# A change to a kernel

A Trainium2 kernel in raw Bass. Each change is traced through the code before it is run; then its result is given, and at the end why.

## The inputs

From the reference program:

~~~python
D_MODEL = 1024
BATCH = 1
SEQ = 512
DEPTH = 2
CONF_WIDTH = 512
CONF_KERNEL = 31
SC_WIDTH = 512
SC_KERNEL = 3
MLA_HEADS = 8
QK_NOPE = 64
QK_ROPE = 32
V_HEAD = 64
Q_LORA = 384
KV_LORA = 256
MLA_WIDTH = MLA_HEADS * V_HEAD
ROPE_THETA = 10000.0
Q_BLOCK = 128
N_BRANCH = 3
LN_EPS = 1e-5
RMS_EPS = 1e-6
DEEPNORM_ALPHA = (2 * DEPTH) ** 0.25
DEEPNORM_BETA = (8 * DEPTH) ** -0.25
ADA_SCALE = 0.5
IN_SIZES = (2 * CONF_WIDTH, CONF_WIDTH, 3 * SC_WIDTH, SC_WIDTH, Q_LORA, KV_LORA, QK_ROPE, MLA_WIDTH, N_BRANCH * D_MODEL)
D_IN = 2 * CONF_WIDTH + CONF_WIDTH + 3 * SC_WIDTH + SC_WIDTH + Q_LORA + KV_LORA + QK_ROPE + MLA_WIDTH + N_BRANCH * D_MODEL
CTX_LEN = 256
GRID_W = 64
N_MIXERS = 2
EXPAND = 2
D_INNER = EXPAND * D_MODEL
MLSTM_HEADS = 4
MLSTM_HEAD_DIM = D_INNER // MLSTM_HEADS
CHUNK = 64
CONV_K = 3
FOURIER_GROUPS = 8
FOURIER_GROUP_DIM = D_INNER // FOURIER_GROUPS
N_MLSTM_LAYERS = (DEPTH + 1) // 2
N_FOURIER_LAYERS = DEPTH // 2
EPS = 1e-6
H = MLSTM_HEADS
def setup_inputs(seed=0):
    out = dict(first_inputs(seed))
    for name, value in second_inputs(seed + 1).items():
        if name != "x":
            out[name + "_2"] = value
    return out
def setup_inputs(seed=0):
    import zlib
    import numpy as np
    out = dict(_drawn_inputs(seed))
    spreads = {}
    factors = {'b_ada': 8.0,
     'conv_a_w': 2.808,
     'conv_a_b': 8.0,
     'ln_a_g': 8.0,
     'ln_a_b': 8.0,
     'q_norm_g': 8.0,
     'kv_norm_g': 8.0,
     'w_uq': 8.0,
     'w_ukv': 4.372,
     'w_c_out': 4.558,
     'm_conv_b_2': 3.446,
     'm_b_i_2': 8.0}
    for name, (base, spread) in spreads.items():
        noise = np.random.default_rng([zlib.crc32(name.encode()), seed]).standard_normal(out[name].shape)
        drawn = base * np.exp(spread * noise) if base else spread * noise
        out[name] = __import__('jax').numpy.asarray(drawn.astype(out[name].dtype))
    for name, factor in factors.items():
        out[name] = (out[name] * factor).astype(out[name].dtype)
    return out
~~~

## The kernel

This version passes the check below. Parts that the changes do not touch are left out, as marked.

~~~python
from contextlib import ExitStack
import numpy as np
import concourse.bass as bass
from concourse import mybir
F32 = mybir.dt.float32
F32R = mybir.dt.float32r
I32 = mybir.dt.int32
ACT = mybir.ActivationFunctionType
ALU = mybir.AluOpType
AX = mybir.AxisListType.X
D = 1024
KT = D // 128
S = 512
# ... lines 14 to 32 left out
FD = E2 // FG
HP = S // 2 + 2
EPS = 1e-6
BLK = 1024
RING = 3
Q_BANK = (0, 1, 4, 5)
KV_BANK = (3, 6)
U_TMP = (0, 1, 3)
ADA_PARTS = 3 * D // S
# ... lines 42 to 65 left out
NVEC = _at
class Count:
    def __init__(self, known):
        self.n, self.at, self.known = 0, {}, known
# ... lines 70 to 75 left out
    def also(self, *label):
        assert label not in self.at, label
        self.at[label] = self.n
    def when(self, *label):
        return self.known[label] if self.known is not None else 1
def program(nc, io, known):
    ctx = ExitStack()
    with ctx:
        base = (nc.sbuf_base + 63) // 64 * 64
        names = [0]
        def at(offset, shape, dtype=F32):
            names[0] += 1
            return nc.alloc_sbuf_tensor_at(f"t{names[0]}_{offset}", list(shape), dtype, offset=base + offset)
        def sem(name):
            return ctx.enter_context(nc.semaphore(name))
        KB = 1024
        R_H, R_U, R_W = 0, 16 * KB, 48 * KB
        R_ADA, R_L, R_B = 84 * KB, 92 * KB, 122 * KB
        R_T, R_Q, R_V, R_C = 138 * KB, 148 * KB, 180 * KB, 196 * KB
        T = 2 * KB
        x = at(R_H, [128, KT, S])
        uH, uL = at(R_U, [128, KT, S], F32R), at(R_U + 16 * KB, [128, KT, S], F32R)
        w_raw = [at(R_W + 4 * KB * i, [128, BLK]) for i in range(RING)]
        w_hi = [at(R_W + 4 * KB * (RING + i), [128, BLK], F32R) for i in range(RING)]
# ... lines 100 to 106 stand in the diff
        PA = TAPS_A - 1
        a_pad, a_acc = at(R_L, [128, NA, PA + S]), at(R_L + 5 * T, [128, NA, S])
        aH, aL = at(R_L + 9 * T, [128, NA, S], F32R), at(R_L, [128, NA, S], F32R)
# ... lines 110 to 112 left out
        tmp = [at(R_T + T * i, [128, S]) for i in range(5)]
# ... lines 114 to 121 left out
        rope = at(R_C, [128, S])
        ident, mask, ones = (at(R_C + T + 512 * i, [128, 128]) for i in range(3))
        vec = at(R_C + 2 * T, [128, NVEC])
# ... lines 125 to 127 left out
        c_act = at(o_small + 128, [128, KT, 4])
        c_t = at(o_small + 256, [128, KT, 4])
        ada = at(o_small + 384, [128, 5, 3 * KT])
        o_small += 384 + 480 + 32
        eps_ln, eps_rms = at(o_small, [128, 1]), at(o_small + 32, [128, 1])
        scale1 = at(o_small + 64, [128, 2, KT])
# ... lines 134 to 136 left out
        ada_acc = [[at(o + T * k, [128, S]) for k in range(2)] for o in (R_ADA + 2 * T, o_small)]
        o_small += 2 * T
        assert base + o_small <= nc.sbuf_usable_end, o_small
        banks = [ctx.enter_context(nc.psum_tensor(f"bank{i}", [128, 512], F32)) for i in range(8)]
        x_park = nc.dram_tensor("x_park", [KT, 128, S], F32, kind="Internal").ap()
        pe_done, act_done, dve_done = sem("pe_done"), sem("act_done"), sem("dve_done")
# ... lines 143 to 151 stand in the diff
        ctx_x = at(100 * KB, [128, KT, CTX])
        ctx_tmp = [at((108 + i) * KB, [128, CTX]) for i in range(5)]
        kH, kL = at(124 * KB, [128, NC, SEQ], F32R), at(136 * KB, [128, NC, SEQ], F32R)
# ... lines 155 to 200 left out
        ctx_landed, dft_landed, mask_landed = sem("ctx_landed"), sem("dft_landed"), sem("mask_landed")
        xm_parked, xc_parked = ([sem(f"{n}_parked{i}") for i in range(2)] for n in ("xm", "xc"))
        s_parked, xc_low = sem("s_parked"), sem("xc_low")
        xm_back, xc_back, s_back = sem("xm_back"), sem("xc_back"), sem("s_back")
# ... lines 205 to 221 left out
        cp, ca, cd = (Count(known and known[i]) for i in range(3))
        p, a, d = cp.mark, ca.mark, cd.mark
        P, A, Dn = cp.when, ca.when, cd.when
        def V(name, l=0, j=0, n=1):
            return vec[:, VEC[name, l] + j:VEC[name, l] + j + n]
# ... lines 227 to 240 left out
        ADA_PAIR = [[(1, 0, 1), (3, 1, 4)], [(2, 1, 2), (2, 2, 3)]]
        ADA_STEPS = sorted([*range(12), *range(0, 12, 3)])
        def ada_block(l, g, n):
# ... lines 244 to 260 stand in the diff
            def load_two_groups(i, l, ahead=2):
                for j in range(24):
                    load_block(i * 24 + (PER_LAYER * l + j), j % RING)
                    for n in range(16):
                        k = ada_block(l, j // 12, n)
                        if ADA_STEPS[n] == j % 12 and (l == 0 or n % 2) and (ahead or k < 96 + 14):
                            sp.wait_ge(ada_sums, i * 32 + (96 * l + 16 * (j // 12) + n + 1))
                            sp.dma_start(ada_raw[k % 2][:], io["w_ada"][i * (32 if l == 0 else 16) + (48 + k + 2)])\
                                .then_inc(ada_landed[k % 2], 16)
            for l in range(L1):
                groups = ADA_PARTS // 2 - (l == L1 - 1)
                with sp.Fori(0, groups) as i:
# ... lines 273 to 276 left out
                with sp.Fori(24, last // RING) as i:
# ... lines 278 to 280 left out
        def _(pool):
            def low_part(b, slot):
                pool.wait_ge(weights_hi, b + 1)
                pool.tensor_tensor(w_lo[slot][:], w_raw[slot][:], w_hi[slot][:].bitcast(F32),
# ... lines 285 to 300 left out
        def _(act):
            split = [0]
            def split_to(n):
                while split[0] < min(n, NBLOCKS):
                    b = split[0]
                    act.wait_ge(raw_landed[b % RING], 16 * (b // RING + 1))
                    if b >= RING:
                        act.wait_ge(pe_done, P("block", b - RING))
# ... lines 309 to 335 stand in the diff
                    .then_inc(act_done, a(l, "y", j))
            def u_high(l, j):
                act.wait_ge(dve_done, Dn(l, "u", j))
                if l and j == 0:
                    act.wait_ge(pe_done, P("block", B_Y(l - 1) + 35))
                act.activation(uH[:, j, :], tmp[U_TMP[j % 3]][:], ACT.Copy).then_inc(act_done, a(l, "uH", j))
            def norm_squares(tiles, js, cols, label, tmp=tmp, ready=None):
                for j in js:
                    if ready:
                        act.wait_ge(*ready(j))
                    if j >= 2:
                        act.wait_ge(pe_done, P(*label, "sq", j - 2))
                    act.activation(tmp[j % 2][:, 0:cols], tiles[:, j, :], ACT.Square).then_inc(act_done, a(*label, "sq", j))
# ... lines 349 to 352 left out
            def norm_high(hi, j, cols, shift, label, tmp=tmp):
                act.wait_ge(dve_done, Dn(*label, "scaled", j))
                act.activation(hi[:, j, :], tmp[3 + j % 2][:, 0:cols], ACT.Identity, bias=shift).then_inc(act_done, a(*label, "uH", j))
            for l in range(L1):
                for j in range(KT):
                    if l:
                        layer_out(l - 1, j)
# ... lines 360 to 366 stand in the diff
                    for j in range(KT):
                        act.dma_start(x_park[j], x[:, j, :]).then_inc(x_parked, 16)
                def evac(dst, bank, label, step, func=ACT.Copy, **kw):
# ... lines 370 to 388 left out
                for j in range(3):
                    act.wait_ge(dve_done, Dn(l, "qn", j))
                    act.activation(qnH[:, j, :], q_lat[:, j, :], ACT.Copy).then_inc(act_done, a(l, "qnH", j))
# ... lines 392 to 395 left out
                for h in range(HEADS):
                    evac(qf[0:NOPE, h, :], banks[Q_BANK[h % 4]][0:NOPE, :], (l, "q", h), None)
                    if h == 2:
                        for j in range(2):
                            act.wait_ge(dve_done, Dn(l, "kn", j))
                            act.activation(knH[:, j, :], kv_lat[:, j, :], ACT.Copy).then_inc(act_done, a(l, "knH", j))
# ... lines 402 to 421 left out
                def probs_unit():
# ... lines 423 to 428 left out
                    act.activation(prob_t[:, u % 2, 0:n], banks[5][:, 0:n], ACT.Copy).then_inc(act_done, a(l, "probs_t", u))
                    unit[0] += 1
                def o_turn(i):
# ... lines 432 to 434 left out
                    act.activation(o_t[:, :, i * 128:(i + 1) * 128], banks[5][:].rearrange("p (c q) -> p c q", c=NA),
                                   ACT.Copy).then_inc(act_done, a(l, "o_t", i))
# ... lines 437 to 462 left out
                for j in range(NA):
                    for k, name in enumerate(("xb", "gc", "gb", "bg")):
                        def mid(j=j, k=k, name=name):
                            act.wait_ge(pe_done, P(l, name, j))
                            if name == "xb":
                                if j:
                                    act.wait_ge(dve_done, Dn(l, "bc", j - 1))
                                act.activation(tmp[2][:], banks[k % 2][:], ACT.Copy).then_inc(act_done, a(l, "xb", j))
# ... lines 471 to 479 left out
                    act.activation(bH[:, j, :], tmp[1][:], ACT.Copy).then_inc(act_done, a(l, "bH", j))
# ... lines 481 to 490 left out
                for j in range(NA):
# ... lines 492 to 503 left out
                    act.activation(cH[:, j, :], tmp[1][:], ACT.Copy, scale=0.5).then_inc(act_done, a(l, "cH", j))
# ... lines 505 to 709 left out
            act.dma_start(mask_b[:], io["anticausal"]).then_inc(mask_landed, 16)
            for h in range(MH):
# ... lines 712 to 715 left out
                for k in range(2):
                    act.wait_ge(pe_done, P("g_row", h, k))
                    act.activation(g_row[:, k, CTX:], banks[4 + k][:], ACT.Copy).then_inc(act_done, a())
                    act.activation(g_row[:, k, 0:CTX], banks[2 + k][:, 0:CTX], ACT.Copy).then_inc(act_done, a("g_row", h, k))
# ... lines 720 to 731 left out
                def values(tiles):
                    for t in tiles:
# ... lines 734 to 736 left out
                        act.activation(vH[:, t, :], banks[V_BANK[t]][:], ACT.Copy).then_inc(act_done, a("vH", h, t))
# ... lines 738 to 746 left out
                def turned(i):
# ... lines 748 to 750 left out
                    act.activation(ptH[:, 0:CTX], banks[2][:, 0:CTX], ACT.Copy).then_inc(act_done, a())
                    act.activation(ptH[:, CTX:], banks[3][:], ACT.Copy).then_inc(act_done, a("ptH", h, i))
                def y_high(c):
# ... lines 754 to 756 left out
                    act.activation(yH[:, c, :], t2[2 + c % 2][:], ACT.Copy, scale=0.25).then_inc(act_done, a("yH", h, c))
# ... lines 758 to 785 left out
                else:
                    act.wait_ge(pe_done, P("h_t", h, NC - 1))
                    act.dma_start(d_raw[:], io["dft"]).then_inc(dft_landed, 16)
                for j in range(KT):
                    if h == MH - 1 and j == 4:
                        act.wait_ge(dft_landed, 16)
                        act.activation(dft1H[:].rearrange("p k c -> p (k c)"), d_raw[:, 0:512], ACT.Copy).then_inc(act_done, a())
                        act.activation(dft2H[:].rearrange("p k c -> p (k c)"), d_raw[:, 512:], ACT.Copy).then_inc(act_done, a("dftH"))
# ... lines 794 to 800 left out
            def fu_evac(g):
                for c in range(2):
# ... lines 803 to 805 left out
                    act.activation(f_uH[:, c, :], banks[c][:], ACT.Copy).then_inc(act_done, a("f_uH", g, c))
                    split_to(B_FU(g) + c + 1 + RING)
            def fy_evac(g):
                for t in range(4):
# ... lines 810 to 812 left out
                    act.activation(f_yH[:, t, :], banks[F_BANK[t % 3]][:, 0:256], ACT.Copy).then_inc(act_done, a("f_yH", g, t))
            def fz_evac(g):
# ... lines 815 to 817 left out
                act.activation(f_b[:], banks[5][:, 0:HP], ACT.Copy, scale=V("not_first")).then_inc(act_done, a("f_b", g))
# ... lines 819 to 824 left out
            def fy_high(g):
                for c in range(2):
                    act.wait_ge(dve_done, Dn("fy", g, c))
                    act.activation(fyH[:, 2 * g + c, :], f_s[c][:], ACT.Copy, scale=0.5).then_inc(act_done, a("fyH", g, c))
# ... lines 829 to 840 left out
            norm_squares(x, range(KT), S, ("nf",), (f_s[0], f_s[1], f_rstd), ready=lambda j: (dve_done, Dn("x3", j)))
            norm_std(S, KT, ("nf",), (f_s[0], f_s[1], f_rstd))
            for j in range(KT):
                act.wait_ge(dve_done, Dn("out", j))
                act.dma_start(io["out"][j], x[:, j, :]).then_inc(out_stored, 16)
            act.wait_ge(out_stored, 16 * KT)
        @block.vector
        def _(dve):
            def wd(*label):
                dve.wait_ge(dve_done, Dn(*label) if label else cd.n)
            def wa(*label):
                dve.wait_ge(act_done, A(*label))
            def wp(*label):
                dve.wait_ge(pe_done, P(*label))
            def low(dst, src, hi, *label):
                dve.tensor_tensor(dst, src, hi.bitcast(F32), ALU.subtract).then_inc(dve_done, d(*label))
            def twice_sigmoid_times(dst, tanh, by, *label):
                dve.scalar_tensor_tensor(dst, tanh, 1.0, by, ALU.add, ALU.mult).then_inc(dve_done, d(*label))
            def low_of(scale, dst, src, hi, *label):
                dve.scalar_tensor_tensor(dst, src, scale, hi.bitcast(F32), ALU.mult, ALU.subtract).then_inc(dve_done, d(*label))
            dve.memset(ones[:], 1.0).then_inc(dve_done, d())
            dve.memset(eps_ln[:], LN_EPS).then_inc(dve_done, d())
            dve.memset(eps_rms[:], RMS_EPS).then_inc(dve_done, d("consts"))
            wa("c_tanh")
# ... lines 865 to 876 stand in the diff
                    else:
                        wd()
                        dve.scalar_tensor_tensor(acc[:], src, c, acc[:], ALU.mult, ALU.add).then_inc(dve_done, d())
                cd.also("ada_first", part)
            def ada_out(row, bias, first, n, at=0):
                dve.tensor_tensor(ada[:, row, first:first + n], banks[7][:, at + first:at + first + n],
                                  V("b_ada", bias, first, n), ALU.add).then_inc(dve_done, d())
            made = [0]
            def products(block):
                l, at = divmod(block, PER_LAYER)
                while made[0] < 16 * ADA_PARTS * (l + 1):
                    g, n = divmod(made[0] - 16 * ADA_PARTS * l, 16)
                    if 12 * g + ADA_STEPS[n] > at:
                        break
                    k = ada_block(l, g, n)
                    which, tile = (n // 8, n % 8) if l == 0 else (n % 2, n // 2)
                    _, col, _ = ADA_PAIR[l][which]
# ... lines 894 to 900 stand in the diff
                        dve.scalar_tensor_tensor(acc[:], src[:], c, acc[:], ALU.mult, ALU.add).then_inc(ada_sums, 1)
                    made[0] += 1
            r_freq, r_phase, r_quarter, r_sign = (V("rope", 0, i)[64:128, :] for i in range(4))
            def scaled_vectors():
                for l in range(L1):
                    for name, n in (("conv_a_w", NA * TAPS_A), ("conv_b_w", NA * TAPS_B)):
                        dve.tensor_scalar(V(name, l, 0, n), V(name, l, 0, n), 0.5, None, ALU.mult).then_inc(dve_done, d())
                for name, n, by in (("m_conv_w", 16 * 9, 0.5), ("m_conv_b", 16, 0.5), ("m_skip", 16, 2.0)):
# ... lines 909 to 916 stand in the diff
                dve.tensor_scalar(turn, ang, 1.0 / (2.0 * np.pi), r_phase, ALU.mult, ALU.add).then_inc(dve_done, d())
                magic = 12582912.0
                for c in (magic, -magic):
                    wd()
                    dve.tensor_scalar(turn, turn, c, None, ALU.add).then_inc(dve_done, d())
                for c in TWO_PI_PARTS:
                    wd()
                    dve.scalar_tensor_tensor(ang, turn, -c, ang, ALU.mult, ALU.add).then_inc(dve_done, d())
                wd()
# ... lines 926 to 944 stand in the diff
                wd()
                dve.tensor_tensor(scale1[:, 1, :], scale1[:, 0, :], V("norm_g", 0, KT * g, KT), ALU.mult).then_inc(dve_done, d())
# ... lines 947 to 950 left out
            def norm_parts(tiles, hi, lo, js, cols, shift, label, tmp=tmp):
                def low_part(j):
                    wa(*label, "uH", j)
                    dve.scalar_tensor_tensor(lo[:, j, :], tmp[3 + j % 2][:, 0:cols], shift(j), hi[:, j, :].bitcast(F32),
                                             ALU.add, ALU.subtract).then_inc(dve_done, d(*label, "uL", j))
                for j in js:
                    if j >= 2:
                        wd(*label, "uL", j - 2)
                    dve.scalar_tensor_tensor(tmp[3 + j % 2][:, 0:cols], tiles[:, j, :], scale1[:, 1, j:j + 1], tmp[2][:, 0:cols],
                                             ALU.mult, ALU.mult).then_inc(dve_done, d(*label, "scaled", j))
                    if j > js[0]:
                        low_part(j - 1)
                low_part(js[-1])
# ... lines 964 to 975 stand in the diff
                        i = j - 1 if l else j
                        if i >= 3:
                            wd(l, "uL", i - 3)
                        if l:
# ... lines 980 to 988 stand in the diff
                    first_ada_part(4)
                    products(B_QL(l) + 2)
                    first_ada_part(5)
# ... lines 992 to 998 left out
                if l == 0:
                    dve.wait_ge(gate_taken, 2)
                    ada_out(0, 0, 2 * KT, KT)
                    cd.also("first_gate")
                for j in range(3):
                    wa(l, "qnH", j)
                    low(qnL[:, j, :], q_lat[:, j, :], qnH[:, j, :], l, "qnL", j)
                products(B_KR(l))
                def rotate(dst, bank, *label):
                    wd()
                    dve.tensor_tensor(tmp[3][64:96, :], bank[64:96, :], rope[64:96, :], ALU.mult).then_inc(dve_done, d())
                    dve.tensor_tensor(tmp[4][64:96, :], bank[96:128, :], rope[96:128, :], ALU.mult).then_inc(dve_done, d())
                    wd()
                    dve.tensor_tensor(dst, tmp[3][64:96, :], tmp[4][64:96, :], ALU.add).then_inc(dve_done, d(*label))
                wp(l, "k_rope")
                rotate(tmp[2][64:96, :], banks[1], l, "k_rope")
                products(B_UQ(l))
                for h in range(HEADS):
                    wp(l, "q", h)
# ... lines 1018 to 1039 left out
                def max_unit():
# ... lines 1041 to 1047 left out
                    dve.tensor_tensor(s[:, i * 128:(i + 1) * 128], s[:, i * 128:(i + 1) * 128], mask[:], ALU.add).then_inc(dve_done, d())
# ... lines 1049 to 1064 left out
                def conv_a(n):
                    while n and conv[0] < conv_ready[0] * TAPS_A:
                        j, k = conv[0] // TAPS_A, conv[0] % TAPS_A
                        src = a_pad[:, j, k:k + S]
                        if k == 0:
                            wd()
                            dve.tensor_scalar(a_acc[:, j, :], src, V("conv_a_w", l, j * TAPS_A), V("conv_a_b", l, j),
                                              ALU.mult, ALU.add).then_inc(dve_done, d(l, "tap", j, 0))
                        else:
                            wd(l, "tap", j, k - 1)
                            dve.scalar_tensor_tensor(a_acc[:, j, :], src, V("conv_a_w", l, j * TAPS_A + k), a_acc[:, j, :],
                                                     ALU.mult, ALU.add).then_inc(dve_done, d(l, "tap", j, k))
# ... lines 1077 to 1103 left out
                for j in range(NA):
                    units(8 + 4 * j, lambda: None)
                    def mid(j=j):
# ... lines 1107 to 1115 left out
                        for k in (1, 2):
                            wd()
                            dve.scalar_tensor_tensor(tmp[2][:], b_pad[:, k:k + S], w(k), tmp[2][:], ALU.mult, ALU.add).then_inc(dve_done, d())
# ... lines 1119 to 1157 left out
                wp(l, "a_mean")
                for j in range(NA):
                    dve.scalar_tensor_tensor(a_acc[:, j, :], banks[2][:], -1.0 / WA, a_acc[:, j, :], ALU.mult, ALU.add)\
# ... lines 1161 to 1176 left out
                for j in range(KT):
# ... lines 1178 to 1181 left out
                    if j % 2 == 0:
                        continue
                    for jj in (j - 1, j):
                        c = 3 * (jj % 2)
                        for k in range(3):
                            n = 3 * jj + k
                            wd()
                            wp(l, "yb", jj, k)
                            twice_sigmoid_times(sig[c + k][:], sig[c + k][:], banks[2 + n % 5][:], l, "gy", jj, k)
                        wd()
                        dve.tensor_tensor(sig[c][:], sig[c][:], sig[c + 1][:], ALU.add).then_inc(dve_done, d())
                        wd()
# ... lines 1194 to 1200 stand in the diff
                dve.wait_ge(x_back, 16 * KT * (l + 1))
                for j in range(KT):
                    wa(l, "wo", j)
                    dve.scalar_tensor_tensor(x[:, j, :], x_old[:, j, :], ALPHA, tmp[j % 2][:], ALU.mult, ALU.add)\
                        .then_inc(dve_done, d(l, "r", j))
                    if j:
                        wd()
                        dve.tensor_tensor(tmp[3][:], x[:, 0, :] if j == 1 else tmp[3][:], x[:, j, :], ALU.add).then_inc(dve_done, d(l, "r_sum", j))
                    if l == L1 - 1 and j == 6:
                        norm_scales(3, 0)
                        norm_recip(CTX, ("nc",), ctx_tmp)
                        norm_parts(ctx_x, cH2, cL2, range(KT), CTX, lambda i: ada[:, 3, i:i + 1], ("nc",), ctx_tmp)
                wp(l, "x_mean")
                for j in range(KT):
                    dve.scalar_tensor_tensor(x[:, j, :], banks[6][:], -1.0 / D, x[:, j, :], ALU.mult, ALU.add)\
# ... lines 1216 to 1224 left out
            norm_parts(x, uH, uL, range(KT), S, lambda j: ada[:, 2, j:j + 1], ("n0",))
# ... lines 1226 to 1229 left out
            def xm_parts(h, c):
                wa("xmH", h, c)
                low(xmL[:], xm_f[c % 2][:], xmH[:], "xmL", h, c)
            def conv(h, c, first=0, last=12):
                w = lambda k: V("m_conv_w", 0, 9 * (NC * h + c) + k)
                bias = V("m_conv_b", 0, NC * h + c)
                acc = c_acc[c % 2]
# ... lines 1237 to 1247 left out
                for out, src, k in order[first:last]:
                    if out is line and k == 3 or out is grid and k == 0:
                        dve.tensor_scalar(out, src, w(k), bias, ALU.mult, ALU.add).then_inc(dve_done, d())
                    else:
                        wd()
                        dve.scalar_tensor_tensor(out, src, w(k), out, ALU.mult, ALU.add).then_inc(dve_done, d())
# ... lines 1254 to 1305 left out
            for bank, lo, hi in ((banks[6], 0, CTX), (banks[7], CTX, SEQ)):
                wa("g_low", lo)
                dve.scalar_tensor_tensor(g_in[0:8, lo:hi], bank[0:8, 0:hi - lo], V("m_b_i")[0:8, :], g_in[0:8, lo:hi],
                                         ALU.add, ALU.add).then_inc(dve_done, d())
                dve.scalar_tensor_tensor(g_z[0:8, lo:hi], bank[32:40, 0:hi - lo], V("m_b_f")[32:40, :], g_z[32:40, lo:hi],
                                         ALU.add, ALU.add).then_inc(dve_done, d())
# ... lines 1312 to 1321 left out
            for k in range(2):
# ... lines 1323 to 1334 left out
                dve.tensor_tensor(g_m[k][0:8, :], g_F[k][0:8, :], g_M[k][0:8, :], ALU.add).then_inc(dve_done, d())
# ... lines 1336 to 1343 left out
            def diag(h, i):
# ... lines 1345 to 1347 left out
                for k, m in enumerate((mask, mask_b)):
                    dve.tensor_tensor(w_dir[:, k, d0:d0 + 128], g_row[:, k, d0:d0 + 128], m[:], ALU.add).then_inc(dve_done, d())
                cd.also("w_diag", h, i)
            def weigh(h, i):
# ... lines 1352 to 1355 left out
                for n, (k, lo, hi) in enumerate(((0, 0, d1), (1, 0, CTX), (1, d0, SEQ))):
                    dve.tensor_tensor_reduce(w_dir[:, k, lo:hi], w_dir[:, k, lo:hi], s_t[:, i, lo:hi], 1.0, 0.0,
                                             ALU.mult, ALU.add, den[:, n:n + 1]).then_inc(dve_done, d())
# ... lines 1359 to 1379 left out
            for h in range(MH):
# ... lines 1381 to 1409 left out
                def head_out(c):
# ... lines 1411 to 1416 left out
                    dve.tensor_tensor(t, t, y_b[:, c, :], ALU.add).then_inc(dve_done, d("y", h, c))
# ... lines 1418 to 1452 left out
                for j in range(KT):
# ... lines 1454 to 1458 left out
                    dve.scalar_tensor_tensor(x[:, j, :], banks[W_BANK[j % 4]][:], ada[:, 2, 2 * KT + j:2 * KT + j + 1], x[:, j, :],
                                             ALU.mult, ALU.add).then_inc(dve_done, d("x2", h, j))
# ... lines 1461 to 1472 left out
            def fz_parts(g):
# ... lines 1474 to 1477 left out
                dve.tensor_tensor(f_t[:, 1, 0:n], banks[4][:, 0:n], f_b[:, 0:n], ALU.add).then_inc(dve_done, d())
# ... lines 1479 to 1502 left out
            for j in range(KT):
                wp("f_out", j)
                dve.scalar_tensor_tensor(x[:, j, :], banks[j % 2][:], ada[:, 4, 2 * KT + j:2 * KT + j + 1], x[:, j, :],
                                         ALU.mult, ALU.add).then_inc(dve_done, d("x3", j))
# ... lines 1507 to 1513 left out
        def _(pe):
            def product(out, wh, wl, xh, xl, start, stop):
                pe.matmul(out, wh, xh, start=start, stop=False)
                pe.matmul(out, wh, xl, start=False, stop=False)
                return pe.matmul(out, wl, xh, start=False, stop=stop)
# ... lines 1519 to 1521 left out
            def chunk(out, tiles, label, ends=()):
                for n, (b, s, xh, xl) in enumerate(tiles):
                    if n == 0 or b != tiles[n - 1][0]:
                        pe.wait_ge(weights_lo, b + 1)
                    wh, wl = w_at(b, s)
                    mm = product(out, wh, wl, xh, xl, n == 0, n == len(tiles) - 1)
                    if b in ends and n + 1 < len(tiles) and tiles[n + 1][0] != b:
                        mm.then_inc(pe_done, p("block", b))
                mm.then_inc(pe_done, p(*label))
                if tiles[-1][0] in ends:
                    cp.also("block", tiles[-1][0])
                for b in ends:
# ... lines 1534 to 1541 stand in the diff
                            pe.wait_ge(weights_lo, b + n + 1)
                        wh, wl = w_at(b + n, k)
                        mm = product(bank[:], wh, wl, xh[:, k, :], xl[:, k, :], k == 0, k == KT - 1)
                        if k == KT - 1:
                            mm.then_inc(pe_done, p(*labels[n]))
                            cp.also("block", b + n)
            def ada_columns(part, sums, taken):
                for which, acc in enumerate(sums):
                    for j in range(4):
                        o = 24 * which + 4 * part + j
# ... lines 1552 to 1558 stand in the diff
                l, n = divmod(b, PER_LAYER)
                if l < L1 and n % 12 == 3 and 12 < n < 12 * ADA_PARTS + 12:
                    g = 6 * l + n // 12 - 1
                    pe.wait_ge(ada_sums, 16 * (g + 1))
                    if n == 15:
                        pe.wait_ge(dve_done, Dn("ada_out", 0) if l else Dn("first_gate"))
                    ada_columns(g % ADA_PARTS, ada_acc[g % 2], ada_taken)
            def sum_rows(bank, tile, n, j, label):
                pe.matmul(bank[:], ones[:], tile, start=(j == 0), stop=(j == n - 1)).then_inc(pe_done, p(*label))
            def context_tile(c):
                b = AB["x", 0, c]
                pe.wait_ge(dve_done, Dn("nc", "uL", KT - 1))
                pe.wait_ge(weights_lo, b + 1)
                for k in range(KT):
                    product(banks[2 + c][:, 0:CTX], *w_at(b, k), cH2[:, k, :], cL2[:, k, :], k == 0, k == KT - 1)
            def norm_sums(js, cols, label, tmp=tmp, bank=3):
                for j in js:
# ... lines 1576 to 1602 stand in the diff
                    gate_columns(4)
                for j in range(3):
                    pe.wait_ge(act_done, A(l, "q_lat_sq", j))
# ... lines 1606 to 1617 left out
                for h in range(HEADS):
# ... lines 1619 to 1624 left out
                    tiles = [(B_UQ(l) + (3 * h + k) // 8, (3 * h + k) % 8, qnH[:, k, :], qnL[:, k, :]) for k in range(3)]
                    ends = [B_UQ(l) + i for i in range(3) if 3 * h <= 8 * i + 7 < 3 * h + 3]
                    chunk(banks[Q_BANK[h % 4]][:], tiles, (l, "q", h), ends)
# ... lines 1628 to 1635 left out
                for t in range(4):
                    pe.wait_ge(act_done, A(l, "v", t - 2) if t >= 2 else A(l, "k", 6 + t))
                    for k in range(2):
                        vh, vl = (w[(b + k) % RING][:].rearrange("p (h c) -> p h c", h=HEADS)[:, :, NOPE:] for w in (w_hi, w_lo))
                        xh, xl = knH[:, k, t * 128:(t + 1) * 128], knL[:, k, t * 128:(t + 1) * 128]
# ... lines 1641 to 1764 left out
                for q in range(4):
# ... lines 1766 to 1769 left out
                    for c in range(2):
                        jj = 2 * q + c
                        for k in range(3):
# ... lines 1773 to 1781 left out
                            b, half = B_Y(l) + 9 * q + 6 + (3 * c + k) // 2, (3 * c + k) % 2
                            xh, xl = ((aH, aL), (bH, bL), (cH, cL))[k]
# ... lines 1784 to 1939 left out
            for h in range(MH):
# ... lines 1941 to 1951 left out
                def turn(i):
# ... lines 1953 to 2078 left out
def layer_blocks(g, l):
# ... lines 2080 to 2082 left out
    part = {n: w[:, off[i]:off[i + 1]] for i, n in enumerate(("a", "ag", "b", "bg", "q", "kv", "kr", "cg", "mg"))}
# ... lines 2084 to 2110 left out
def vectors_of(g):
# ... lines 2112 to 2134 left out
    rope = np.zeros((128, 4), np.float32)
    rope[64:, 0] = np.tile(inv, 4)
# ... lines 2137 to 2178 left out
def second_layout(g):
    c, k = np.arange(FD)[:, None], np.arange(128)[None, :]
    ang = 2 * np.pi * (c * k % FD) / FD
# ... lines 2182 to 2185 left out
    ang = 2 * np.pi * (n * q % S) / S
# ... lines 2187 to 2194 left out
def layout(inputs):
    g = {k: np.asarray(v) for k, v in inputs.items()}
    vectors = vectors_of(g)
    blocks = [b for l in range(L1) for b in layer_blocks(g, l)]
    blocks += second_blocks(g)
    ada = [w.reshape(KT, 128, ADA_PARTS, S).transpose(2, 0, 1, 3) for w in (*g["w_ada"], *g["w_ada_2"])]
    ada = np.concatenate([a.reshape(-1, 128, S) for a in (ada[0], np.stack([ada[1], ada[3]], axis=1), ada[2])])
# ... lines 2202 to 2214 left out
def kernel(**inputs):
# ... lines 2216 to 2218 left out
    def build(known):
        nc = bacc.Bacc("TRN2", target_bir_lowering=False, num_devices=1)
        io = {n: nc.dram_tensor(n, a.shape, mybir.dt.from_np(a.dtype), kind="ExternalInput").ap() for n, a in arrays.items()}
        io["out"] = nc.dram_tensor("out", (KT, 128, S), F32, kind="ExternalOutput").ap()
# ... lines 2223 to 2227 left out
~~~

## The check

Each version is built for the chip and then run in the instruction-level simulator with its race detector on. The run must end, and the outputs must be finite and agree with the reference within bounds. A version can fail by a data race, a semaphore race, a deadlock, NaN or inf, wrong values, a read of memory that it has not written, or a refusal by the build. The simulator fills memory that was never written with NaN and refuses most reads of bytes that still belong to an earlier tile.

## Change 1, to the kernel above

~~~diff
--- before.py
+++ after.py
@@ -100,7 +100,7 @@
         w_lo = [at(R_W + 4 * KB * (2 * RING + i), [128, BLK], F32R) for i in range(RING)]
         ada_raw = [at(R_ADA + T * i, [128, S]) for i in range(2)]
         ada_row = at(136 * KB, [128, S])
-        ada_first = [at(o * KB, [128, 2, S]) for o in (*range(92, 133, 4), *range(148, 164, 4), 144, *range(164, 196, 4))]
+        ada_first = [at(o * KB, [128, 2, S]) for o in (*range(92, 133, 4), *range(148, 164, 4), 92, *range(164, 196, 4))]
         q_lat, kv_lat = at(R_L, [128, 3, S]), at(R_L + 3 * T, [128, 2, S])
         qnH, qnL = at(R_L + 5 * T, [128, 3, S], F32R), at(R_L + 8 * T, [128, 3, S], F32R)
         knH, knL = at(R_L + 11 * T, [128, 2, S], F32R), at(R_L + 13 * T, [128, 2, S], F32R)
@@ -143,9 +143,10 @@
         weights_hi, weights_lo = sem("weights_hi"), sem("weights_lo")
         raw_landed = [sem(f"raw_landed{i}") for i in range(RING)]
         ada_landed = [sem(f"ada_landed{i}") for i in range(2)]
-        ada_first_landed = [sem(f"ada_first_landed{i}") for i in range(ADA_PARTS)]
+        ada_first_landed = [sem(f"ada_first_landed{i}") for i in range(4 * ADA_PARTS)]
         ada_sums, ada_taken, gate_taken = sem("ada_sums"), sem("ada_taken"), sem("gate_taken")
-        c_landed, consts_landed, pos_landed, x_landed = (sem(f"{n}_landed") for n in ("c", "consts", "pos", "x"))
+        c_landed, vec_landed, consts_landed, pos_landed = (sem(f"{n}_landed") for n in ("c", "vec", "consts", "pos"))
+        x_landed = [sem(f"x_landed{i}") for i in range(2)]
         x_parked, x_back, out_stored = sem("x_parked"), sem("x_back"), sem("out_stored")
         cH2, cL2 = at(84 * KB, [128, KT, CTX], F32R), at(92 * KB, [128, KT, CTX], F32R)
         xcH, xcL = at(100 * KB, [128, NC, SEQ], F32R), at(112 * KB, [128, NC, SEQ], F32R)
@@ -244,17 +245,28 @@
             return g * 16 + n if l == 0 else 96 + g * 8 + n // 2
         @block.sync
         def _(sp):
+            def first_ada(k):
+                sp.dma_start(ada_first[k][:], io["w_ada"][2 * k:2 * k + 2].rearrange("t p c -> p t c")).then_inc(ada_first_landed[k], 16)
             sp.dma_start(c_in[:], io["c_cols"]).then_inc(c_landed, 16)
-            sp.dma_start(vec[:], io["vectors"]).then_inc(consts_landed, 16)
+            first_ada(1)
+            first_ada(3)
+            for r in range(RING):
+                sp.dma_start(w_raw[r][:], io["blocks"][r]).then_inc(raw_landed[r], 16)
+            sp.dma_start(vec[:], io["vectors"]).then_inc(vec_landed, 16)
+            first_ada(9)
+            first_ada(11)
+            for j in range(KT // 2, KT):
+                sp.dma_start(x[:, j, :], io["x"][j]).then_inc(x_landed[1], 16)
+            for k in (4, 12, 5, 13, 6, 14, 7):
+                first_ada(k)
+            sp.wait_ge(dve_done, Dn("ada_first", 0))
+            first_ada(15)
             sp.dma_start(ident[:], io["ident"]).then_inc(consts_landed, 16)
             sp.dma_start(mask[:], io["causal"]).then_inc(consts_landed, 16)
-            for k in range(1, 16, 2):
-                sp.dma_start(ada_first[k][:], io["w_ada"][2 * k:2 * k + 2].rearrange("t p c -> p t c"))\
-                    .then_inc(ada_first_landed[k // 4], 16)
-            for r in range(RING):
-                sp.dma_start(w_raw[r][:], io["blocks"][r]).then_inc(raw_landed[r], 16)
             for k in range(2):
                 sp.dma_start(ada_raw[k][:], io["w_ada"][48 + k]).then_inc(ada_landed[k], 16)
+            for k in range(16, 24):
+                first_ada(k)
             def load_block(b, slot):
                 sp.wait_ge(weights_lo, b + 1)
                 sp.dma_start(w_raw[slot][:], io["blocks"][b + RING]).then_inc(raw_landed[slot], 16)
@@ -309,27 +321,22 @@
                     act.activation(w_hi[b % RING][:], w_raw[b % RING][:], ACT.Copy).then_inc(weights_hi, 1)
                     split[0] += 1
             def first_ada(k):
-                act.dma_start(ada_first[k][:], io["w_ada"][2 * k:2 * k + 2].rearrange("t p c -> p t c")).then_inc(ada_first_landed[k // 4], 16)
-            for k in range(0, 16, 2):
+                act.dma_start(ada_first[k][:], io["w_ada"][2 * k:2 * k + 2].rearrange("t p c -> p t c")).then_inc(ada_first_landed[k], 16)
+            for k in (0, 2, 8, 10):
                 first_ada(k)
                 if k == 0:
-                    act.dma_start(tmp[0][:].bitcast(I32), io["positions"].partition_broadcast(128)).then_inc(pos_landed, 16)
+                    act.dma_start(tmp[2][:].bitcast(I32), io["positions"].partition_broadcast(128)).then_inc(pos_landed, 16)
                     act.wait_ge(c_landed, 16)
                     act.activation(c_t[:], c_in[:], ACT.Tanh, scale=0.5).then_inc(act_done, a("c_tanh"))
-            def row_out(part):
-                act.wait_ge(pe_done, P("ada_row", part))
-                if part > 1:
-                    act.wait_ge(pe_done, P("ada_columns", part - 2))
-                act.activation(ada_row[0:1, :], banks[6][0:1, :], ACT.Copy).then_inc(act_done, a("ada_row", part))
-            for j in range(KT):
-                act.dma_start(x[:, j, :], io["x"][j]).then_inc(x_landed, 16)
-            for k in range(16, 24):
-                first_ada(k)
-            act.wait_ge(dve_done, Dn("rope_angle"))
-            act.activation(rope[64:128, :], tmp[1][64:128, :], ACT.Sin).then_inc(act_done, a("rope_sin"))
-            row_out(1)
-            row_out(3)
+            def row_out(half):
+                act.wait_ge(pe_done, P("ada_row", half))
+                if half:
+                    act.wait_ge(pe_done, P("ada_columns", half - 1))
+                act.activation(ada_row[0:1, :], banks[6][0:1, :], ACT.Copy).then_inc(act_done, a("ada_row", half))
+            for j in range(KT // 2):
+                act.dma_start(x[:, j, :], io["x"][j]).then_inc(x_landed[0], 16)
             split_to(3)
+            row_out(0)
             def layer_out(l, j):
                 act.wait_ge(dve_done, Dn(l, "x_norm", j))
                 act.activation(x[:, j, :], x[:, j, :], ACT.Identity, bias=V("ln_b", l, j), scale=V("ln_g", l, j))\
@@ -360,7 +367,12 @@
                         if j:
                             u_high(l, j - 1)
                     else:
+                        if j == KT // 2:
+                            row_out(1)
                         u_high(l, j)
+                if l == 0:
+                    act.wait_ge(dve_done, Dn("rope_angle"))
+                    act.activation(rope[64:128, :], tmp[4][64:128, :], ACT.Sin).then_inc(act_done, a("rope_sin"))
                 if l:
                     u_high(l, KT - 1)
                     act.wait_ge(act_done, A(l - 1, "y", KT - 1))
@@ -865,12 +877,13 @@
             dve.tensor_scalar(c_t[:], c_t[:], 0.5, 0.5, ALU.mult, ALU.add).then_inc(dve_done, d())
             wd()
             dve.tensor_tensor(c_act[:], c_t[:], c_in[:], ALU.mult).then_inc(dve_done, d("c_act"))
-            def first_ada_part(part):
-                acc = ada_acc[part // 2][0] if part < 4 else tmp[4]
+            def first_ada_part(part, tiles=KT):
+                acc = ada_acc[part][0] if part < 2 else tmp[4]
                 if part == 5:
                     dve.wait_ge(gate_taken, 1)
-                dve.wait_ge(ada_first_landed[part], 64)
-                for k in range(KT):
+                for k in range(tiles):
+                    if k % 2 == 0:
+                        dve.wait_ge(ada_first_landed[4 * part + k // 2], 16)
                     src, c = ada_first[4 * part + k // 2][:, k % 2, :], c_act[:, k, 0:1]
                     if k == 0:
                         dve.tensor_scalar(acc[:], src, c, None, ALU.mult).then_inc(dve_done, d())
@@ -894,7 +907,8 @@
                     acc, src, c = ada_acc[g % 2][which], ada_raw[k % 2], c_act[:, tile, col:col + 1]
                     dve.wait_ge(ada_landed[k % 2], 16 * (k // 2 + 1))
                     if tile == 0:
-                        dve.wait_ge(ada_taken, 2 + max(6 * l + g - 1, 0))
+                        if 6 * l + g > 1:
+                            dve.wait_ge(ada_taken, 6 * l + g - 1)
                         dve.tensor_scalar(acc[:], src[:], c, None, ALU.mult).then_inc(ada_sums, 1)
                     else:
                         dve.wait_ge(ada_sums, made[0] - (l and 1))
@@ -909,8 +923,8 @@
                     dve.tensor_scalar(V(name, 0, 0, n), V(name, 0, 0, n), by, None, ALU.mult).then_inc(dve_done, d())
             def rope_angle():
                 dve.wait_ge(pos_landed, 16)
-                ang, turn = tmp[1][64:128, :], tmp[2][64:128, :]
-                dve.tensor_copy(ang, tmp[0][64:128, :].bitcast(I32)).then_inc(dve_done, d())
+                ang, turn = tmp[4][64:128, :], tmp[2][64:128, :]
+                dve.tensor_copy(ang, tmp[2][64:128, :].bitcast(I32)).then_inc(dve_done, d())
                 wd()
                 dve.tensor_scalar(ang, ang, r_freq, None, ALU.mult).then_inc(dve_done, d())
                 wd()
@@ -926,19 +940,20 @@
                 dve.tensor_scalar(ang, ang, r_quarter, None, ALU.add).then_inc(dve_done, d())
                 wd()
                 dve.tensor_scalar(ang, ang, 3.1415925, -3.1415925, ALU.min, ALU.max).then_inc(dve_done, d("rope_angle"))
+            def first_half(half):
+                wp("ada_columns", half)
+                for k in range(2):
+                    ada_out(0, 0, KT * k + 4 * half, 4)
+                cd.also("first_out", half)
+                wd()
+                dve.tensor_scalar(scale1[:, 0, 4 * half:4 * half + 4], ada[:, 0, KT + 4 * half:KT + 4 * half + 4], 1.0, None, ALU.add)\
+                    .then_inc(dve_done, d())
+                dve.wait_ge(x_landed[half], 16 * KT // 2)
+                wd()
             wd()
             first_ada_part(0)
-            dve.wait_ge(consts_landed, 48)
-            scaled_vectors()
-            rope_angle()
-            first_ada_part(2)
-            wa("rope_sin")
-            dve.tensor_scalar(rope[64:128, :], rope[64:128, :], r_sign, None, ALU.mult).then_inc(dve_done, d("rope"))
-            wp("ada_columns", 3)
-            dve.wait_ge(ada_taken, 2)
-            wd()
-            ada_out(0, 0, 0, 2 * KT)
-            cd.also("first_out")
+            dve.wait_ge(vec_landed, 16)
+            first_half(0)
             def norm_scales(row, g):
                 wd()
                 dve.tensor_scalar(scale1[:, 0, :], ada[:, row, KT:2 * KT], 1.0, None, ALU.add).then_inc(dve_done, d())
@@ -964,12 +979,18 @@
             def x_norm(l, j):
                 dve.tensor_tensor(x[:, j, :], x[:, j, :], tmp[2][:], ALU.mult).then_inc(dve_done, d(l, "x_norm", j))
             for l in range(L1):
-                if l == 0:
-                    dve.wait_ge(x_landed, 16 * KT)
-                wd()
-                dve.tensor_scalar(scale1[:, 0, :], ada[:, l, KT:2 * KT], 1.0, None, ALU.add).then_inc(dve_done, d())
-                wd()
+                if l:
+                    wd()
+                    dve.tensor_scalar(scale1[:, 0, :], ada[:, l, KT:2 * KT], 1.0, None, ALU.add).then_inc(dve_done, d())
+                    wd()
                 for j in range(KT + 2):
+                    if l == 0 and j == KT // 2:
+                        for i in (j - 2, j - 1):
+                            wa(l, "uH", i)
+                            low(uL[:, i, :], tmp[U_TMP[i % 3]][:], uH[:, i, :], l, "uL", i)
+                        first_ada_part(1)
+                        first_ada_part(3, KT // 2)
+                        first_half(1)
                     if l and j < KT:
                         x_norm(l - 1, j)
                     if l and 0 < j <= KT or l == 0 and j < KT:
@@ -980,9 +1001,16 @@
                             wa(l - 1, "y", i)
                         dve.tensor_scalar(tmp[U_TMP[i % 3]][:], x[:, i, :], scale1[:, 0, i:i + 1], ada[:, l, i:i + 1],
                                           ALU.mult, ALU.add).then_inc(dve_done, d(l, "u", i))
-                    if j >= 2:
+                    if j >= 2 and (l or j - 2 not in (KT // 2 - 2, KT // 2 - 1)):
                         wa(l, "uH", j - 2)
                         low(uL[:, j - 2, :], tmp[U_TMP[(j - 2) % 3]][:], uH[:, j - 2, :], l, "uL", j - 2)
+                if l == 0:
+                    wd()
+                    rope_angle()
+                    dve.wait_ge(consts_landed, 32)
+                    scaled_vectors()
+                    wa("rope_sin")
+                    dve.tensor_scalar(rope[64:128, :], rope[64:128, :], r_sign, None, ALU.mult).then_inc(dve_done, d("rope"))
                 products(B_QL(l) + 1)
                 if l == 0:
                     wd()
@@ -1194,7 +1222,7 @@
                         dve.tensor_tensor(sig[c][:], sig[c][:], sig[c + 2][:], ALU.add).then_inc(dve_done, d(l, "m", jj))
                         wa(l, "mH", jj)
                         low_of(0.5, mL[:, jj, :], sig[c][:], mH[:, jj, :], l, "mL", jj)
-                dve.wait_ge(ada_taken, 2 + ADA_PARTS * (l + 1))
+                dve.wait_ge(ada_taken, ADA_PARTS * (l + 1))
                 for which, (bias, _, row) in enumerate(ADA_PAIR[l]):
                     ada_out(row, bias, 0, 3 * KT, 3 * KT * which)
                 cd.also("ada_out", l)
@@ -1534,8 +1562,10 @@
                     pair_columns(b)
             def u_chunk(bank, b, label):
                 chunk(bank[:], [(b, k, uH[:, k, :], uL[:, k, :]) for k in range(KT)], label, (b,))
-            def first_chunks(out, b, labels, ready, xh=uH, xl=uL):
+            def first_chunks(out, b, labels, ready, xh=uH, xl=uL, middle=None):
                 for k in range(KT):
+                    if k == KT // 2 and middle:
+                        middle()
                     pe.wait_ge(dve_done, ready(k))
                     for n, bank in enumerate(out):
                         if k == 0:
@@ -1552,7 +1582,7 @@
                         mm = pe.matmul(banks[7][:, o:o + 1], acc[:, 128 * j:128 * (j + 1)], ones[:, 0:1], start=True, stop=True)
                 mm.then_inc(taken, 1)
             def gate_columns(part):
-                pe.wait_ge(dve_done, Dn("first_out"))
+                pe.wait_ge(dve_done, Dn("first_out", 1))
                 pe.wait_ge(dve_done, Dn("ada_first", part))
                 ada_columns(part, [tmp[4]], gate_taken)
             def pair_columns(b):
@@ -1576,27 +1606,34 @@
                     pe.wait_ge(act_done, A(*label, "sq", j))
                     pe.matmul(banks[bank][:, 0:cols], ones[:], tmp[j % 2][:, 0:cols], start=(j == 0), stop=(j == KT - 1))\
                         .then_inc(pe_done, p(*label, "sq", j))
-            pe.wait_ge(dve_done, Dn("c_act"))
-            for part in range(4):
-                if part % 2 == 0:
+            def first_scale(half):
+                part, k0 = 2 + half, half * KT // 2
+                if half:
+                    pe.wait_ge(act_done, A("ada_row", 0))
+                for k in range(k0, KT):
+                    if k % 2 == 0:
+                        pe.wait_ge(ada_first_landed[4 * part + k // 2], 16)
+                    mm = pe.matmul(banks[6][0:1, :], c_act[:, k, 0:1], ada_first[4 * part + k // 2][:, k % 2, :],
+                                   start=(k == k0), stop=(k == KT - 1))
+                mm.then_inc(pe_done, p("ada_row", half))
+                pe.wait_ge(dve_done, Dn("ada_first", half))
+                for j in range(4):
+                    o = 4 * half + j
+                    pe.matmul(banks[7][:, o:o + 1], ada_acc[half][0][:, 128 * j:128 * (j + 1)], ones[:, 0:1], start=True, stop=True)
+                if half:
                     pe.wait_ge(dve_done, Dn("ada_first", part))
-                    ada_columns(part, ada_acc[part // 2][:1], ada_taken)
-                    continue
-                pe.wait_ge(ada_first_landed[part], 64)
-                if part > 1:
-                    pe.wait_ge(act_done, A("ada_row", part - 2))
-                for k in range(KT):
-                    mm = pe.matmul(banks[6][0:1, :], c_act[:, k, 0:1], ada_first[4 * part + k // 2][:, k % 2, :],
-                                   start=(k == 0), stop=(k == KT - 1))
-                mm.then_inc(pe_done, p("ada_row", part))
-                pe.wait_ge(act_done, A("ada_row", part))
+                pe.wait_ge(act_done, A("ada_row", half))
                 for j in range(4):
                     o = 4 * part + j
-                    mm = pe.matmul(banks[7][:, o:o + 1], ada_row[0:1, 128 * j:128 * (j + 1)], ones[0:1, 0:1], start=True, stop=True)
-                mm.then_inc(pe_done, p("ada_columns", part))
+                    if half:
+                        pe.matmul(banks[7][:, o:o + 1], tmp[4][:, 128 * j:128 * (j + 1)], ones[:, 0:1], start=True, stop=False)
+                    mm = pe.matmul(banks[7][:, o:o + 1], ada_row[0:1, 128 * j:128 * (j + 1)], ones[0:1, 0:1], start=not half, stop=True)
+                mm.then_inc(pe_done, p("ada_columns", half))
+            pe.wait_ge(dve_done, Dn("c_act"))
+            first_scale(0)
             for l in range(L1):
                 first_chunks([banks[0], banks[1], banks[4]], B_QL(l), [(l, "q_lat", j) for j in range(3)],
-                             lambda k: Dn(l, "uL", k))
+                             lambda k: Dn(l, "uL", k), middle=(lambda: first_scale(1)) if l == 0 else None)
                 pe.wait_ge(act_done, A(l, "q_lat", 1))
                 u_chunk(banks[1], B_KVL(l), (l, "kv_lat", 0))
                 if l == 0:
~~~

### Trace

1. Hunks in order.
 - `ada_first[15]` moves from 144 KiB to 92 KiB.
 - `ada_first_landed` grows from 6 to 24 semaphores; `vec_landed` is new; `x_landed` becomes two.
 - SP queue: loads reordered, with a wait on `Dn("ada_first", 0)` before tile pair 15.
 - ACT queue: loads 0, 2, 8, 10; positions go to `tmp[2]`; `row_out` takes a half; Sin moves after the u loop and reads `tmp[4]`.
 - DVE: `first_ada_part` gets `tiles`, per-pair waits and new accumulators; `ada_taken` thresholds drop by 2; `first_half` is new; the layer-0 u loop breaks at j = 4; `rope_angle` and `scaled_vectors` move later.
 - PE: `first_chunks` gets `middle`; `first_scale(half)` uses banks 6 and 7; `gate_columns` waits on `first_out, 1`.

2. Addresses of `ada_first`. `range(92,133,4)` gives 11 entries, k = 0..10 at 92..132. `range(148,164,4)` gives k = 11..14. Then k = 15 is at 92, and k = 16..23 are at 164..192. Only 15 shares bytes, with k = 0. Is k = 0 still being read when 15 lands? Its readers are the DVE part 0 instructions k = 0, 1, and SP holds `first_ada(15)` behind `sp.wait_ge(dve_done, Dn("ada_first", 0))`, marked after part 0's last instruction. Closed. `q_lat` also starts at 92 KiB, but ACT writes it after PE's `q_lat` marks, which follow `first_scale(1)` on PE, where pair 15 is read; the skill's tensor-engine page states that matmuls complete in program order.

3. Is every pair loaded once? ACT: 0, 2, 8, 10. SP: 1, 3, 9, 11, then 4, 12, 5, 13, 6, 14, 7, 15, then 16..23. That is 24 loads, each with its own semaphore, awaited at 16. Readers: DVE part 0 waits 0..3, part 1 waits 4..7, part 3 with four tiles waits 12, 13. PE waits 8..11 in half 0, and for k = 4..7 of part 3 waits `12 + 2` and `12 + 3`, that is 14, 15. Parts 4 and 5 wait 16..23. No semaphore holds two loads in flight.

4. Other counts. `x_landed[0]` takes four ACT loads, 64; `x_landed[1]` takes four SP loads, 64; the wait `16 * KT // 2` is 64. `vec_landed` is 16, before the first use of `V("b_ada")` in `first_half(0)`. `consts_landed` now counts ident and mask, 32. PE later reaches ident only after `Dn("ada_first", 4)`, which DVE issues after that wait. `ACT.Tanh` needs `c_landed` only.

5. First trip, half 0. PE waits `c_act`, which also follows the `ones` memset. Bank 6 accumulates k = 0..7 of part 2 with start at k = 0. ACT's `row_out(0)` copies it after `P("ada_row", 0)`. PE writes bank 7 columns 0..3 from `ada_acc[0][0]`, waits `A("ada_row", 0)`, and writes columns 8..11. DVE adds bias to 0..3 and 8..11, and forms `scale1` columns 0..3 from `ada` 8..11. The columns agree; `wd()` stands between them and after.

6. Half 1, sums. Part 3 is split: DVE folds tiles 0..3 into `tmp[4]`, PE takes tiles 4..7 in bank 6 with `start=(k == k0)`, k0 = 4. The two meet in bank 7, columns 12..15: first matmul `start=True, stop=False`, second `start=not half`, that is False. Could another start clear the bits between them? For each j the pair is adjacent in issue order; the next j's start clears bits over the bank but, by the skill's PSUM page, not data. Columns 4..7 and the finished columns keep their values. Nothing is lost.

7. Bank conflicts. Can PE write bank 7 while DVE reads it for half 0? PE's bank 7 writes of half 1 follow `Dn("ada_first", 1)`, which DVE marks after `first_half(0)`. Bank 6 is rewritten only after `A("ada_row", 0)`. The open groups in banks 0, 1, 4 are other banks. `ada_row` is overwritten by `row_out(1)` only after `P("ada_columns", 0)`. After `first_half(1)` the next bank 7 write waits `Dn("first_out", 1)`. No overlap.

8. Is there a wait cycle at j = 4? DVE first issues `low` for i = 2 and 3, needing uH 2 and 3; ACT does `u_high(0..3)` before `row_out(1)`. PE passes ready(0..3), enters `first_scale(1)`, and needs pairs 14 and 15, `ada_first` 1 and 3, and `ada_row` 1. DVE supplies both parts before waiting `P("ada_columns", 1)`; ACT supplies the row after `P("ada_row", 1)`, which PE marks before its DVE waits. SP's stall on part 0 needs pairs 0..3, already issued. Each wait is met.

9. The u loop. j = 3 writes u3 in `tmp[0]` after `wd(uL, 0)`. j = 4 does lows 2, 3, then u4 in `tmp[1]` after uL 1. j = 4 and 5 skip their lows, j - 2 being 2 and 3. j = 6 writes u6 in `tmp[0]` after uL 3, then low 4; j = 9 ends with low 7. Each uL is written once, under one label, and in time for PE's ready(k).

10. `tmp[4]` and `tmp[2]`. `tmp[4]` is part 3's accumulator; PE's read ends before `ada_columns 1`, which DVE awaits before `rope_angle` writes it. ACT's Sin reads it after `Dn("rope_angle")`, and DVE waits `rope_sin` before part 4 overwrites it. In `tmp[2]` the positions are copied out, with `wd()` standing before `turn` is written there. ACT's later norm uses of `tmp[2]` follow its own wait for the angle. Rope inputs r_freq and the like lie in `vec`, which has landed.

11. `ada_taken`. `first_scale` no longer increments it, so all thresholds fall by 2. g = 2 waits 1, so group 0 is taken; layer 1 g = 0 waits 5, so group 4, the last in `ada_acc[0]`, is taken. The final wait is 6(l + 1). For g = 0 and 1 no wait remains: are `ada_acc[0][0]` and `[1][0]` free? PE's reads precede `ada_columns 1`, which DVE has awaited before any `products` call. Closed.

12. Remaining: x_park stores on ACT follow `u_high(7)`, hence DVE's u 7 and both x loads. Twenty more semaphores are not totalled here against the number a kernel can take; other uses of old labels would also lie in left-out lines. Printed uses agree with the new labels.

13. The riskiest access is pair 15 landing on pair 0's bytes, closed by `sp.wait_ge(dve_done, Dn("ada_first", 0))`; next is the split accumulation in bank 7, closed by its adjacent matmuls. No fault stands on the printed lines, so a pass is forecast.

Verdict before the run: it passes the check (chance of passing: 88 in 100).

### Result

The version passed the check. It also gave the right result on a Trainium2 chip.

## Why change 1 passed

A near version read memory that it had not written, or went out of bounds:

~~~text
RuntimeError: Attempt to read data for sbuf tensor t31_147456_79 (id: 36) accessed memory that's potentially conflicting with
  - t63_149504_111 (line 88, 
~~~

From that version to this one:

~~~diff
--- before.py
+++ after.py
@@ -101,5 +101,5 @@
         ada_raw = [at(R_ADA + T * i, [128, S]) for i in range(2)]
         ada_row = at(136 * KB, [128, S])
-        ada_first = [at(o * KB, [128, 2, S]) for o in (*range(92, 133, 4), *range(148, 164, 4), 144, *range(164, 196, 4))]
+        ada_first = [at(o * KB, [128, 2, S]) for o in (*range(92, 133, 4), *range(148, 164, 4), 92, *range(164, 196, 4))]
         q_lat, kv_lat = at(R_L, [128, 3, S]), at(R_L + 3 * T, [128, 2, S])
         qnH, qnL = at(R_L + 5 * T, [128, 3, S], F32R), at(R_L + 8 * T, [128, 3, S], F32R)
@@ -258,6 +258,8 @@
             for j in range(KT // 2, KT):
                 sp.dma_start(x[:, j, :], io["x"][j]).then_inc(x_landed[1], 16)
-            for k in (4, 12, 5, 13, 6, 14, 7, 15):
+            for k in (4, 12, 5, 13, 6, 14, 7):
                 first_ada(k)
+            sp.wait_ge(dve_done, Dn("ada_first", 0))
+            first_ada(15)
             sp.dma_start(ident[:], io["ident"]).then_inc(consts_landed, 16)
             sp.dma_start(mask[:], io["causal"]).then_inc(consts_landed, 16)
~~~

The easiest place to break was pair 15, `ada_first[15]`, 4 KiB wide. At 144 KiB it covered `tmp[3]` (144 KiB) and `tmp[4]` (146 KiB). The passing kernel could keep it there because its u loop ran after `first_out`, and `tmp[4]` was an accumulator only for parts 4 and 5.

This change starts the u loop before half 1. `U_TMP = (0, 1, 3)` puts u 2 in `tmp[3]`, and `first_ada_part(3, KT // 2)` accumulates in `tmp[4]`, while PE still has to read pair 15 in `first_scale(1)`.

The message names 147456 = 144 KiB, which is pair 15, and 149504 = 146 KiB, the offset of `tmp[4]`. The writer is therefore likely part 3's accumulator; the text is cut off, so `tmp[3]` may also be listed.

The new place, 92 KiB, is pair 0's. The line that keeps it right is `sp.wait_ge(dve_done, Dn("ada_first", 0))`: pair 0 is read only by DVE's part 0, so pair 15 lands after its last read. The deciding rule, that the simulator refuses most reads of bytes another tensor has taken, comes from the message and the stated check; the addresses come from the code.

The trace in hindsight. The forecast was right. Step 2 decided it: among the staged pairs, pair 15 shares bytes with pair 0 only, and SP's wait on part 0 orders the landing. The trace did not ask why pair 15 left 144 KiB, so the clash at the bytes of `tmp[4]` that the near run shows, and the overlap with `tmp[3]`, go unmentioned. Step 2's ACT write of `q_lat` and step 4's first use of `ident` on PE rested on left-out lines. The pass settles step 12's doubts about the semaphore total and old labels.

To carry over. When a change moves scratch writes ahead of the last read of a staged load, compute the byte range of every staging tile against that scratch, and for a tile moved onto another's bytes find the wait that covers the first tile's last reader.
